# A change to a kernel

A Trainium2 kernel in raw Bass. Each change is traced through the code before it is run; then its result is given, and at the end why.

## The inputs

From the reference program:

~~~python
D_MODEL = 1024
BATCH = 1
SEQ = 512
DEPTH = 1
DEC_BATCH = 1
DEC_SEQ = 1024
PAST_LEN = 128
ATT_HEADS = 4
ATT_QK_DIM = 64
ATT_V_DIM = 2 * ATT_QK_DIM
ATT_WIDTH = ATT_HEADS * ATT_V_DIM
Q_BLOCK = 128
HG_HEADS = 4
HG_K = 128
HG_V = 128
HG_WIDTH = HG_HEADS * HG_V
HG_CHUNK = 64
MIX_WIDTH = ATT_WIDTH + HG_WIDTH
IN_SPLITS = (ATT_HEADS * 2 * ATT_QK_DIM, ATT_HEADS * 2 * ATT_QK_DIM, ATT_WIDTH,
             HG_HEADS * HG_K, HG_HEADS * HG_K, HG_HEADS * HG_K, HG_WIDTH, HG_WIDTH)
IN_WIDTH = sum(IN_SPLITS)
N_EXPERTS = 16
EC_CAPACITY = 2
EXPERT_FF = 1024
EPS = 1e-6
kernel_name = 'hybrid_diffattn_hgrn2_ec_encoder'
_drawn_inputs = setup_inputs
def setup_inputs(seed: int = 0) -> dict:
    key = jax.random.key(seed)
    ks = jax.random.split(key, 20)
    nrm = jax.random.normal
    f32 = jnp.float32
    return {
        'x_prompt': nrm(ks[0], (BATCH, SEQ, D_MODEL), f32),
        'x_sample': nrm(ks[1], (DEC_BATCH, DEC_SEQ, D_MODEL), f32),
        'norm_mix_g': 1.0 + 0.02 * nrm(ks[2], (DEPTH, D_MODEL), f32),
        'w_in': nrm(ks[3], (DEPTH, D_MODEL, IN_WIDTH), f32) * D_MODEL ** -0.5,
        'lambda_q1': 0.1 * nrm(ks[4], (DEPTH, ATT_QK_DIM), f32),
        'lambda_k1': 0.1 * nrm(ks[5], (DEPTH, ATT_QK_DIM), f32),
        'lambda_q2': 0.1 * nrm(ks[6], (DEPTH, ATT_QK_DIM), f32),
        'lambda_k2': 0.1 * nrm(ks[7], (DEPTH, ATT_QK_DIM), f32),
        'diff_subln_g': 1.0 + 0.02 * nrm(ks[8], (DEPTH, ATT_V_DIM), f32),
        'hgrn_lb': 0.5 * nrm(ks[9], (DEPTH, 2, HG_HEADS * HG_K), f32),
        'hgrn_norm_g': 1.0 + 0.02 * nrm(ks[10], (DEPTH, HG_V), f32),
        'w_out': nrm(ks[11], (DEPTH, MIX_WIDTH, D_MODEL), f32) * MIX_WIDTH ** -0.5,
        'norm_ffn_g': 1.0 + 0.02 * nrm(ks[12], (DEPTH, D_MODEL), f32),
        'w_router': nrm(ks[13], (DEPTH, D_MODEL, N_EXPERTS), f32) * D_MODEL ** -0.5,
        'w_gate': nrm(ks[14], (DEPTH, N_EXPERTS, D_MODEL, EXPERT_FF), f32) * D_MODEL ** -0.5,
        'w_up': nrm(ks[15], (DEPTH, N_EXPERTS, D_MODEL, EXPERT_FF), f32) * D_MODEL ** -0.5,
        'w_down': nrm(ks[16], (DEPTH, N_EXPERTS, EXPERT_FF, D_MODEL), f32) * EXPERT_FF ** -0.5,
        'final_norm_g': 1.0 + 0.02 * nrm(ks[17], (D_MODEL,), f32),
    }
def setup_inputs(seed=0):
    import zlib
    import numpy as np
    out = dict(_drawn_inputs(seed))
    spreads = {}
    factors = {'lambda_k1': 3.092,
     'lambda_q2': 3.058,
     'diff_subln_g': 4.29,
     'hgrn_norm_g': 4.728,
     'norm_ffn_g': 4.133,
     'final_norm_g': 2.872}
    for name, (base, spread) in spreads.items():
        noise = np.random.default_rng([zlib.crc32(name.encode()), seed]).standard_normal(out[name].shape)
        drawn = base * np.exp(spread * noise) if base else spread * noise
        out[name] = __import__('jax').numpy.asarray(drawn.astype(out[name].dtype))
    for name, factor in factors.items():
        out[name] = (out[name] * factor).astype(out[name].dtype)
    return out
~~~

## The kernel

This version passes the check below. Parts that the changes do not touch are left out, as marked.

~~~python
import itertools
from contextlib import ExitStack, contextmanager
from dataclasses import dataclass
import numpy as np
import concourse.bass as bass
from concourse import mybir
F32 = mybir.dt.float32
F32R = mybir.dt.float32r
I32 = mybir.dt.int32
U32 = mybir.dt.uint32
ALU = mybir.AluOpType
ACT = mybir.ActivationFunctionType
# ... lines 13 to 16 left out
BLK = 512
BC = BLK // P
HEADS = 4
QK = 64
T_SAMPLE, T_PROMPT = 1024, 512
N_TOK = T_SAMPLE + T_PROMPT
COL_AQ, COL_AK, COL_AV, COL_HQ, COL_HFF, COL_HFB, COL_HI, COL_HG = range(0, 8 * BLK, BLK)
HALF = DT // 2
CUTS = 2
EXPERTS = 16
FF = 1024
FT = FF // P
CAP_SAMPLE, CAP_PROMPT = 2 * T_SAMPLE // EXPERTS, 2 * T_PROMPT // EXPERTS
SLOTS = CAP_PROMPT + CAP_SAMPLE
# ... lines 31 to 40 stand in the diff
    t = np.arange(32)[None, :]
    m = np.zeros((32, 12, 32), np.float32)
    m[:, 0] = m[:, 6] = s == t
    for k in range(1, 6):
        half = 1 << (k - 1)
        pair = (s // (2 * half) == t // (2 * half)) & (s // half != t // half)
        m[:, k] = pair & (s < t)
        m[:, 6 + k] = pair & (s > t)
    return np.tile(m, (4, 1, 1))
def distances():
    p = np.arange(P)[:, None]
    u = np.arange(2 * T_SAMPLE - P)[None, :]
    return -np.abs(p + T_SAMPLE - P - u).astype(np.float32)
class Line:
    def __init__(self, sem):
        self.sem, self.end = sem, 0
class Signal:
    def __init__(self, line, per, ahead=True, times=HEADS):
        self.sem, self.per = line.sem, per
        self.fresh = ahead and line.end == 0
        self.start = per if self.fresh else line.end
        line.end = self.start + times * per
# ... lines 63 to 66 left out
class Uses:
    def __init__(self, uses):
        self.uses = uses
    def before(self, i, name):
        n = [u[0] for u in self.uses].index(name)
        _, signal, k = self.uses[n - 1]
        return signal.sem, signal.at(i if n else i - 1, k)
@contextmanager
def semaphores(nc, prefix):
    made = {}
    def sem(name):
        if name not in made:
            made[name] = Line(nc.alloc_semaphore(f"{prefix}_{name}"))
        return made[name]
    yield sem
    nc.clear_and_free_semaphores([line.sem for line in made.values()])
    nc.all_engine_barrier()
class Carrier:
    def __init__(self, eng, cells, constant):
        self.eng, self.cells, self.constant, self.count = eng, cells, constant[:, 0:1], 0
    def __call__(self, part=slice(None)):
        n = self.count % self.cells.shape[-1]
        self.count += 1
        self.eng.tensor_tensor(self.cells[part, n:n + 1], self.constant[part, :], self.constant[part, :], ALU.add)
def keep_clock(pe, bank, ident, count):
    for _ in range(count):
        pe.matmul(bank[:, 0:P], ident[:], ident[:], start=True, stop=True)
class Rounds:
# ... lines 95 to 110 stand in the diff
        if n:
            dve.wait_ge(self.sem, n)
        if what == 0:
            dve.max(eight, table).then_inc(self.sem, 1)
        elif what == 1:
            dve.max_index(places, eight, table).then_inc(self.sem, 1)
        else:
            dve.match_replace(table, eight, table, -2.0).then_inc(self.sem, 1)
# ... lines 119 to 122 left out
def build(nc, x_s, x_p, g_mix, w_in, lq1, lk1, lq2, lk2, subln, lb_cols, hg_norm, w_out, g_ffn,
# ... lines 124 to 127 left out
    with ExitStack() as whole:
        keep = lambda name, shape, dt=F32: whole.enter_context(nc.sbuf_tensor(name, shape, dt))
        psum = whole.enter_context(nc.psum_tensor("psum", [P, 8 * BLK], F32))
        banks = [psum[:, b * BLK:(b + 1) * BLK] for b in range(8)]
        ident = keep("ident", [P, P])
        aff, aff_last = keep("aff", [CHOICE_ROWS, T_SAMPLE // 2]), keep("aff_last", [CHOICE_ROWS, HALF_P])
        shares, index = keep("shares", [CHOICE_ROWS, P]), keep("index", [CHOICE_ROWS, P], U32)
        index_cols, gate_cols = keep("index_cols", [P, 3, EXPERTS], I32), keep("gate_cols", [P, 2, EXPERTS])
        minus_half = keep("minus_half", [P, BC])
        with ExitStack() as mixer:
            mix(nc, mixer, x_s, x_p, g_mix, w_in, lq1, lk1, lq2, lk2, subln, lb_cols, hg_norm, w_out, g_ffn, w_router,
                masks_in, dist_in, ident_in, ident, minus_half, psum, banks, aff, aff_last, shares, index, index_cols, gate_cols, h2_dram, y_dram, turned_dram)
        with ExitStack() as ffn:
            experts(nc, ffn, w_gate, w_up, w_down, g_final, ident, minus_half, psum, banks, index_cols, gate_cols, h2_dram, y_dram, out_p, out_s)
class Constants:
    def __init__(self, nc, ctx, sem, ident, minus_half, aff, shares, ins):
        keep = lambda name, shape: ctx.enter_context(nc.sbuf_tensor(name, shape, F32))
        self.ins, self.ident, self.minus_half, self.aff, self.shares = ins, ident, minus_half, aff, shares
# ... lines 146 to 153 left out
        plain = lambda name: sem(name).sem
        self.ident_in, self.loaded, self.exps = plain("ident_in"), plain("loaded"), plain("const_exps")
        self.halved, self.filled, self.chain = plain("halved"), plain("filled"), plain("const_chain")
        self.FILLED, self.CHAINED = 2 * HEADS + 2, 9
    def load_ident(self, sp):
        sp.dma_start(self.ident[:], self.ins["ident"]).then_inc(self.ident_in, 16)
# ... lines 160 to 182 left out
    def vector(self, dve):
# ... lines 184 to 190 left out
        dve.tensor_tensor(lb_r[:], self.lb_raw[:], self.lb_raw[:], ALU.subtract).then_inc(chain, 1)
        dve.wait_ge(self.exps, 2)
        dve.scalar_tensor_tensor(self.neg_lam[:], self.lam_exp[:, 1:2], -LAM_INIT, self.lam_exp[:, 0:1],
                                 ALU.add, ALU.subtract).then_inc(chain, 1)
        dve.reciprocal(lb_r[:], lb_e[:]).then_inc(chain, 1)
        dve.tensor_scalar(att_g[:], att_g[:], 1.0 - LAM_INIT, None, ALU.mult).then_inc(chain, 1)
        dve.wait_ge(chain, 5)
        dve.tensor_tensor(lb_e[:], lb_e[:], lb_r[:], ALU.mult).then_inc(chain, 1)
        dve.wait_ge(chain, 7)
        dve.tensor_tensor(lb[:], lb_e[:], lb_e[:], ALU.subtract).then_inc(chain, 1)
        dve.wait_ge(chain, 8)
        dve.tensor_scalar(self.one_minus_lb[:], lb[:], -1.0, 1.0, ALU.mult, ALU.add).then_inc(chain, 1)
# ... lines 203 to 216 left out
def overlay(nc, ctx, size, layouts):
# ... lines 218 to 221 left out
    ctx.enter_context(nc.sbuf_tensor(f"held_{next(iter(layouts[0]))}", [P, size // 4], F32))
    return made
def mixer_memory(nc, ctx):
    sb = lambda name, shape, dt=F32: ctx.enter_context(nc.sbuf_tensor(name, shape, dt))
    s, p, o = Memory(), Memory(), Memory()
    T, TP, KB = T_SAMPLE, T_PROMPT, 1024
# ... lines 228 to 232 left out
    table = sb("table", [P, 2 * T - P])
# ... lines 234 to 243 left out
    of_s, of_p, of_o = overlay(nc, ctx, 64 * KB, (
# ... lines 245 to 257 left out
    of_s, of_p, of_o = overlay(nc, ctx, 32 * KB, (
# ... lines 259 to 261 left out
    for m, of, end in ((s, of_s, ""), (p, of_p, "_p")):
# ... lines 263 to 277 left out
    for m, of, end in ((s, of_h, ""), (p, of_p_late, "_p")):
        m.gate, m.at = of[f"gate{end}"], of[f"at{end}"]
        m.fup = [of[f"fup{end}"][:, d, :] for d in range(2)]
    for m, of, end in ((s, of_a, ""), (p, of_p_late, "_p")):
# ... lines 282 to 292 left out
def normalise(sem, g, T, x, g_mix, consts, tiles, mem, before=None, turned_dram=None):
    NT = T // P
    signal = lambda name, per: Signal(sem(f"n_{name}"), per, ahead=False, times=1)
# ... lines 296 to 308 left out
    def tensor(pe):
        def body(step):
            kind, t = step
            if kind == "turn":
# ... lines 313 to 315 left out
                for b in range(2):
                    if t >= len(tiles):
                        read = hi_done if before else lo_done
                        pe.wait_ge(read.sem, read.at(0, 2 * (t - len(tiles)) + b))
# ... lines 320 to 348 left out
    def vector(dve):
        def body(step):
            kind, t = step
            if kind == "square":
                dve.wait_ge(squared.sem, squared.at(0, t))
                dve.tensor_scalar(ms[:, t:t + 1], ss[:, t:t + 1], 1.0 / D, EPS, ALU.mult, ALU.add).then_inc(summed.sem, 1)
            elif kind == "scale":
# ... lines 356 to 360 left out
                dve.scalar_tensor_tensor(mem.h[t % H][:], mem.xt[t][:], rstd[:, t:t + 1], mem.g_row[:],
                                         ALU.mult, ALU.mult).then_inc(scaled.sem, 1)
            elif kind == "split" and not before:
                for b in range(2):
                    dve.wait_ge(hi_done.sem, hi_done.at(0, 2 * t + b))
                    part = (slice(None), slice(4 * b, 4 * b + 4), slice(t * P, (t + 1) * P))
                    dve.tensor_tensor(mem.hT_lo[part], chunked(bank(t, b)), mem.hT_hi[part].bitcast(F32),
                                      ALU.subtract).then_inc(lo_done.sem, 1)
# ... lines 369 to 381 left out
    of = lambda tile, q: tile[:, 2 * q:2 * q + 2, :]
# ... lines 383 to 406 left out
class Projection:
    def __init__(self, sem, T, cols, ring, by_dve, banks, w_in, mem, before=None, rows=None):
        self.by_block = before is None
        self.cols, self.ring, self.mem, self.banks, self.before, self.rows = cols, ring, mem, banks, before, rows
# ... lines 411 to 487 left out
    def piece(self, n):
        u, b, part = n // (CUTS * self.NB), n // CUTS % self.NB, n % CUTS
        steps = [("unit", u, b, part)]
# ... lines 491 to 497 left out
def beside(slots, proj, lead=0):
    pieces = CUTS * proj.units * proj.NB
    out, done, passed = [("split", 0)], 0, 0
    counted = lambda step: weight(step, proj.NB)
    total = sum(map(counted, slots))
    for step in slots:
# ... lines 504 to 508 left out
        done = upto
# ... lines 510 to 521 left out
def spread(host, filler, counted):
    total = sum(map(counted, host))
    out, done, passed = [], 0, 0
    for step in host:
# ... lines 526 to 529 left out
        done = upto
# ... lines 531 to 541 left out
def mix(nc, ctx, x_s, x_p, g_mix, w_in, lq1, lk1, lq2, lk2, subln, lb_cols, hg_norm, w_out, g_ffn, w_router,
        masks_in, dist_in, ident_in, ident, minus_half, psum, banks, aff, aff_last, shares, index, index_cols, gate_cols, h2_dram, y_dram, turned_dram):
    sem = ctx.enter_context(semaphores(nc, "m"))
# ... lines 545 to 548 left out
    mem_s.pairs = [psum[:, 0:2 * BLK], psum[:, 2 * BLK:4 * BLK]]
# ... lines 550 to 566 left out
    for step, of in in_last.items():
        at = joined[1].index(("h", step)) + 1
# ... lines 569 to 579 left out
        elif step[1] not in (0, 11):
# ... lines 581 to 587 left out
    done = [of for steps in at_tile.values() for of in steps] + begun
# ... lines 589 to 599 left out
        def heads(body, steps, units, then=None, lone_steps={}, other=tile):
# ... lines 601 to 614 left out
        for kind, step in first_tiles:
# ... lines 616 to 620 left out
        for kind, step in opening:
# ... lines 622 to 649 left out
        for kind, step in ending:
# ... lines 651 to 656 left out
    with nc.Block() as block:
        @block.sync
        def _(sp):
# ... lines 660 to 664 left out
            begin, loads = h_s.loads
# ... lines 666 to 670 left out
            load, _ = n_p.loads
# ... lines 672 to 679 left out
        def _(pe):
# ... lines 681 to 683 left out
        def _(act):
# ... lines 685 to 687 left out
        def _(dve):
# ... lines 689 to 691 left out
        def _(pool):
# ... lines 693 to 695 left out
def hgrn(sem, g, T, w_in, masks_in, consts, banks, mem, after, rows):
    plain, sem = sem, lambda name: plain(f"h_{name}")
    NT, NB = T // P, T // BLK
    ident, lb, one_minus_lb, hg_g, carried, minus_half = (
        consts.ident, consts.lb, consts.one_minus_lb, consts.hg_g, consts.carried, consts.minus_half)
    X, FAR, TURN = banks[0:4], banks[4], banks[5]
# ... lines 702 to 708 left out
    added = Signal(sem("added"), 2 * NB)
# ... lines 710 to 720 left out
    mean = Signal(sem("mean"), NB)
# ... lines 722 to 745 left out
    for s in range(4):
        uses = []
        for step in slots:
# ... lines 749 to 754 left out
            if step[0] == "state" and ds_bank(*step[1:]) == s:
                d, b = step[1:]
                done = min((b + 1) * BC, NT - 1) if d == 0 else min((NB - b) * BC, NT - 1)
# ... lines 758 to 776 left out
        at = T // 2 - (T >> (k - 1))
# ... lines 778 to 800 left out
    def tensor(pe):
        start_signals(pe, [proj.summed, v_turned, *level_read, k_turned, added, o_summed, o_turned])
        def body(step, i, j):
# ... lines 804 to 814 left out
            elif kind == "level":
                k = step[1]
                to = level_bank(k)
# ... lines 818 to 949 left out
    def vector(dve):
# ... lines 951 to 971 left out
        def body(step, i, j):
# ... lines 973 to 992 left out
            elif kind == "level":
# ... lines 994 to 1003 left out
                if k < 6:
                    to = mem.diag if k == 0 else mem.masked[k % 2]
# ... lines 1006 to 1012 left out
                if k == 6:
                    dve.wait_ge(summed_up.sem, summed_up.at(i, 4))
                    both = by_tile(mem.diag)
                    dve.tensor_tensor(mem.masked[0][:, 0:NT * 32].rearrange("p (w t) -> p w t", t=32), both[:, :, 0, :],
                                      both[:, :, 1, :], ALU.add).then_inc(summed_up.sem, 1)
            elif kind == "state":
# ... lines 1019 to 1022 left out
                add = X[ds_bank(d, b)]
                for n in (range(BC) if d == 0 else reversed(range(BC))):
                    w = b * BC + n
                    event, to = (w, w + 1) if d == 0 else (NT - 1 - w, w - 1)
# ... lines 1027 to 1109 left out
def attention(sem, g, T, w_in, dist_in, consts, banks, mem, before):
    plain, sem = sem, lambda name: plain(f"a_{name}")
    NT, NB = T // P, T // BLK
    ident, slope_cols, neg_lam, att_g, carried, minus_half = (
# ... lines 1114 to 1138 left out
    last = proj.units * NB
# ... lines 1140 to 1182 left out
    first = [("pieces", n) for n in range(last)]
    first[4 * NB:4 * NB] = [("take", 0), ("take", 1)]
    first = beside_at(first, proj)
# ... lines 1186 to 1188 left out
    def apart(step):
# ... lines 1190 to 1206 left out
    low = small[:, 3, :]
# ... lines 1208 to 1287 left out
    def scalar(act):
        start_signals(act, [proj.hi, proj.land_act, k_first, q_first, v_rows, exped, w_rows, squared])
        def body(step, i, j):
# ... lines 1291 to 1293 left out
            elif kind == "land":
# ... lines 1295 to 1302 left out
                for b in range(NB):
                    act.wait_ge(proj.summed.sem, proj.summed.at(j, (2 * n + 1) * NB + b))
                    to, of = mem.land[n][:, b * BLK:(b + 1) * BLK], proj.banks[proj.bank_of(n, b)]
                    act.copy(to, of).then_inc(proj.land_act.sem, 1)
# ... lines 1307 to 1346 left out
    def vector(dve):
        carry = Carrier(dve, carried[0], minus_half)
        start_signals(dve, [proj.lo, slopes, taken, biased, ratio, weighed, scales, rescaled, normed, mixed])
        def body(step, i, j):
# ... lines 1351 to 1374 left out
            elif kind == "scores":
# ... lines 1376 to 1381 left out
                dve.tensor_tensor_reduce(out=scores[m][:, 0:T], in0=psum, in1=mem.dist[:, at:at + T],
                                         scale=slope_now, scalar=BIG, op0=ALU.add, op1=ALU.min,
                                         accum_out=low[:, m:m + 1]).then_inc(biased.sem, 1)
            elif kind == "weigh":
# ... lines 1386 to 1394 left out
                dve.tensor_scalar(cross[:, 1:2], cross[:, 0:1], row_sum[:, 0, q:q + 1], neg_lam[:, 0:1],
                                  ALU.mult, ALU.mult).then_inc(ratio.sem, 1)
                dve.wait_ge(ratio.sem, ratio.at(i, 3 * t + 2))
                dve.wait_ge(w_turned.sem, w_turned.at(i, NB * (t - 2) + NB - 1))
                dve.scalar_tensor_tensor(weights[t % 2][:, 0:T], probs[t % 2][1][:, 0:T], cross[:, 1:2],
                                         probs[t % 2][0][:, 0:T], ALU.mult, ALU.add).then_inc(weighed.sem, 1)
            elif kind == "mean":
# ... lines 1402 to 1407 left out
                dve.tensor_tensor(ms[:, 0:BC], ss[:, 0:BC], inv[:, 0:BC], ALU.mult).then_inc(scales.sem, 1)
                dve.wait_ge(scales.sem, scales.at(i, 4 * b + 1))
                dve.tensor_tensor(ms[:, 4:4 + BC], ms[:, 0:BC], inv[:, 0:BC], ALU.mult).then_inc(scales.sem, 1)
                dve.wait_ge(scales.sem, scales.at(i, 4 * b + 2))
                dve.tensor_scalar(ms[:, 8:8 + BC], ms[:, 4:4 + BC], 1.0 / P, EPS, ALU.mult,
                                  ALU.add).then_inc(scales.sem, 1)
            elif kind == "norm":
                b = step[1]
                dve.wait_ge(powed.sem, powed.at(i, b))
                dve.tensor_tensor(rstd[:, 4:4 + BC], rstd[:, 0:BC], inv[:, 0:BC], ALU.mult).then_inc(rescaled.sem, 1)
                dve.wait_ge(rescaled.sem, rescaled.at(i, b))
                dve.wait_ge(o_turned.sem, o_turned.at(i, b - 1))
                dve.tensor_tensor(mem.normed[:], chunked(OUT),
                                  rstd[:, 4:4 + BC].unsqueeze(2).to_broadcast([P, BC, P]),
                                  ALU.mult).then_inc(normed.sem, 1)
            elif kind == "mix":
# ... lines 1424 to 1426 left out
                dve.tensor_scalar(out, TURN[:].unsqueeze(1), att_g[:, 0:1], None, ALU.mult).then_inc(mixed.sem, 1)
        return body
    def gpsimd(pool):
        start_signals(pool, [powed])
        def body(step, i, j):
            kind = step[0]
            if kind == "mean":
# ... lines 1434 to 1441 left out
def project_out(sem, xs, w_out, g_ffn, w_router, consts, banks, mem, aff, aff_last, shares, index, index_cols, gate_cols, h2_dram, y_dram, rows, before_h, before):
    NT = N_TOK // P
    ident, minus_half = consts.ident, consts.minus_half
    plain = lambda name: sem(f"o_{name}").sem
    w_in = [plain(f"w_in{s}") for s in range(len(mem.raw))]
    x_in = [plain(f"x_in{s}") for s in range(2)]
    g_in, r_in = plain("g_in"), plain("r_in")
    w_hi, w_lo = plain("w_hi"), plain("w_lo")
    m_hi, m_lo, m_used = plain("m_hi"), plain("m_lo"), plain("m_used")
    added, squared, mean, powed, normed = (plain(s) for s in ("added", "squared", "mean", "powed", "normed"))
    y_out, h_out = [plain(f"y_out{s}") for s in range(2)], [plain(f"h_out{s}") for s in range(2)]
    turned, h_turned, logits = plain("turned"), plain("h_turned"), plain("logits")
    highest, exped, inverse, shared, shares_turned, placed = (plain(s) for s in ("highest", "exped", "inverse", "shared", "shares_turned", "placed"))
    chosen = Rounds(plain("chosen"), aff, aff_last, shares, index)
    xr, x1, h2 = mem.xr, mem.x1, mem.h2
    small = mem.small
    ss, ms, rstd, top, total, inv = (small[:, n, :] for n in range(6))
    e_row, a_row = small[:, 6, :], small[:, 7, :]
    chunked = lambda bank: bank[:].rearrange("p (n c) -> p n c", c=P)
    SUMS, TURNS, LOGITS, TURNED = (banks[6:8], banks[0:2]), banks[2:4], banks[4], banks[5]
    x_of = lambda t: xs[0][t * P:(t + 1) * P, :] if t < T_SAMPLE // P else xs[1][t * P - T_SAMPLE:(t + 1) * P - T_SAMPLE, :]
    def mixed_half(u):
        tile, half = u // 2, 1 - u % 2
        return mem.mixT[tile][:, half * HALF:(half + 1) * HALF, :]
    one, two, three = (slice(first, first + EXPERTS) for first in GROUPS)
    every, low, high = slice(None), slice(0, CAP_PROMPT), slice(CAP_PROMPT, P)
    best, index_f, back_shares, back_index, apart, later = (
# ... lines 1469 to 1476 stand in the diff
        if t >= NT - 2:
            at -= 2
            return aff_last[first:first + EXPERTS, at * P:(at + 1) * P]
        return aff[first:first + EXPERTS, at * P:(at + 1) * P]
    order = [5, 6, 7, 4, *range(HALF)]
    slot = [2, 2, 2, 2, 0, 1, 2, 0]
    in_heads = {("level", 0): [("fetch", 0)], ("level", 3): [("weights", 0)], ("level", 5): [("fetch", 1)],
                ("level", 7): [("weights", 1)], ("state", 0, 0): [("fetch", 2)], ("o", 0): [("weights", 2)]}
    in_last = {("start",): [("fetch", 3)], ("level", 3): [("weights", 3)]}
    early = in_heads, in_last
    beside = {("exp", 0, 1): [("split", 0)], ("weigh", 0): [("split", 1)], ("pieces", 1): [("sum", 0, 0)],
              ("pieces", 2): [("sum", 0, 1)], ("weigh", 1): [("weights", 4), ("weights", 5)], ("pieces", 3): [("sum", 0, 2)],
              ("weigh", 2): [("weights", 6), ("weights", 7)], ("turn", 2, 0): [("sum", 0, 3)],
# ... lines 1490 to 1522 stand in the diff
        sp.dma_start(mem.router[:], w_router).then_inc(r_in, 16)
    def late_loads(sp):
        for held in (before.signals["taken"], before.signals["v_turned"]):
            sp.wait_ge(held.sem, held.last(HEADS - 1))
        for n in range(HALF, DT):
            earlier = slot[:n].count(slot[n])
            if earlier:
                sp.wait_ge(w_lo, n - slot[:n][::-1].index(slot[n]))
            load(sp, n)
        for t in range(NT + 1):
            if t < NT:
                if t == 1:
                    sp.wait_ge(before.signals["scored"].sem, before.signals["scored"].last(HEADS - 1))
                if t >= 2:
                    sp.wait_ge(added, 2 * (t - 1))
# ... lines 1538 to 1540 left out
            if t:
                at = (t - 1) * P
                sp.wait_ge(added, 2 * t)
# ... lines 1544 to 1549 left out
    def tensor(pe):
        def body(step):
            kind, t = step[0:2]
            if kind == "sum":
                u = 2 * t + step[2] // 2
                if step[2] == 0:
# ... lines 1556 to 1559 left out
                    else:
                        pe.wait_ge(added, 2 * (t - 1))
                if step[2] % 2 == 0:
                    pe.wait_ge(m_lo, u + 1)
                for at in range(2 * step[2], 2 * step[2] + 2):
# ... lines 1565 to 1567 left out
                    for h in range(2):
                        out = SUMS[t % 2][h][:]
# ... lines 1570 to 1575 left out
            elif kind == "turn":
                pe.wait_ge(normed, t + 1)
                for b in range(2):
                    if t:
                        pe.wait_ge(h_turned, 2 * (t - 1) + b + 1)
                    for n in range(4):
                        at = (4 * b + n) * P
                        mm = pe.transpose(TURNS[b][:, n * P:(n + 1) * P], h2[t % 2][:, at:at + P], ident[:])
                    mm.then_inc(turned, 1)
            elif kind == "top":
                if t == 0:
                    pe.wait_ge(r_in, 16)
                pe.wait_ge(h_turned, 2 * (t + 1))
                if t:
                    pe.wait_ge(exped, t)
                else:
                    pe.wait_ge(before.signals["mixed"].sem, before.signals["mixed"].last(HEADS - 1))
                for n in range(DT):
# ... lines 1594 to 1609 stand in the diff
                for n, of in enumerate((index_f, best)):
                    mm = pe.transpose(SUMS[t][n][:, 0:EXPERTS], of[rows, :], ident[rows, rows])
                mm.then_inc(columns_turned, 1)
        return body
    def scalar(act):
        def body(step):
            kind, t = step[0:2]
            if kind == "split":
                u = t
                if u < 2:
# ... lines 1620 to 1627 left out
            elif kind == "weights":
                n = t
                act.wait_ge(w_in[slot[n]], 16 * (slot[:n].count(slot[n]) + 1))
                if n == 0:
                    act.wait_ge(rows.sem, rows.last(0))
# ... lines 1633 to 1637 left out
            elif kind == "turn":
# ... lines 1639 to 1643 left out
            elif kind == "square":
                act.wait_ge(added, 2 * t + 2)
# ... lines 1646 to 1649 left out
                act.activation(mem.junk[:], x1[t % 2][:], ACT.Square, accum_out=ss[:, t:t + 1]).then_inc(squared, 1)
            elif kind == "route":
                act.wait_ge(highest, t + 1)
                if t:
                    act.wait_ge(shared, t)
                act.activation(e_row, LOGITS[:, 0:EXPERTS], ACT.Exp, bias=top[:, t:t + 1],
                               accum_out=total[:, t:t + 1]).then_inc(exped, 1)
            elif kind == "place":
# ... lines 1658 to 1664 stand in the diff
        def body(step):
            kind, t = step[0:2]
            if kind == "mean":
# ... lines 1668 to 1677 stand in the diff
                pool.tensor_tensor(mem.w_lo[:, u % 2, :, :], mixed_half(u),
                                  mem.w_hi[:, u % 2, :, :].bitcast(F32), ALU.subtract).then_inc(m_lo, 1)
        return body
    def vector(dve):
        def body(step):
            kind, t = step[0:2]
            if kind == "weights":
                n = t
                dve.wait_ge(w_hi, n + 1)
                dve.tensor_tensor(mem.wo_lo[order[n]], mem.raw[slot[n]][:], mem.wo_hi[order[n]].bitcast(F32),
                                  ALU.subtract).then_inc(w_lo, 1)
            elif kind == "rows":
# ... lines 1690 to 1694 left out
                for h in range(2):
                    part = slice(h * BLK, (h + 1) * BLK)
                    dve.tensor_tensor(x1[t % 2][:, part], SUMS[t % 2][h][:], xr[t % 2][:, part],
                                      ALU.add).then_inc(added, 1)
            elif kind == "mean":
                dve.wait_ge(squared, t + 1)
                dve.tensor_scalar(ms[:, t:t + 1], ss[:, t:t + 1], 1.0 / D, EPS, ALU.mult, ALU.add).then_inc(mean, 1)
            elif kind == "norm":
# ... lines 1703 to 1708 left out
                dve.scalar_tensor_tensor(h2[t % 2][:], x1[t % 2][:], rstd[:, t:t + 1], mem.g_row[:], ALU.mult,
                                         ALU.mult).then_inc(normed, 1)
            elif kind == "top":
                dve.wait_ge(logits, t + 1)
                dve.tensor_reduce(top[:, t:t + 1], LOGITS[:, 0:EXPERTS], AX_X, ALU.max, negate=True).then_inc(highest, 1)
            elif kind == "route":
                dve.wait_ge(exped, t + 1)
                dve.reciprocal(inv[:, t:t + 1], total[:, t:t + 1]).then_inc(inverse, 1)
                dve.wait_ge(inverse, t + 1)
                if t:
                    dve.wait_ge(shares_turned, t)
                dve.tensor_scalar(a_row, e_row, inv[:, t:t + 1], None, ALU.mult).then_inc(shared, 1)
            elif kind == "choose":
# ... lines 1722 to 1757 stand in the diff
    RAW, PARTS, PAIRS, UNITS = 8, 4, EXPERTS // 2, 3 * DT
    Q = DT // 2
    LATE, SLOTS_Y, NT = 4, 4, N_TOK // P
    FIRST_LATE = EXPERTS - LATE
    LOOPED = FIRST_LATE // 2
    of_tiles = [16, 19, 22, 25, 28, 40, 43, 46, 49, 52, 71, 73]
    of_late = [(66, 67), (75, 76), (90, 91)]
    with ExitStack() as c:
        sem = c.enter_context(semaphores(nc, "e"))
        sb = lambda name, shape, dt=F32: c.enter_context(nc.sbuf_tensor(name, shape, dt))
# ... lines 1768 to 1788 left out
        when = {**{q: u for q, u in enumerate(of_tiles)}, **{NT + 2 * f + part: us[part] for f, us in enumerate(of_late) for part in range(2)}}
        in_turn = sorted(when, key=lambda q: when[q]) + [NT + 2 * LATE - 1, NT + 2 * LATE - 2]
        rank = {q: n + 1 for n, q in enumerate(in_turn)}
        beside = lambda u, later: [q for q in in_turn if when.get(q) == u - later]
# ... lines 1793 to 1810 left out
        gathered = Signal(sem("gathered"), 32 + 16, ahead=False)
        scattered = Signal(sem("scattered"), 2 * 32, ahead=False)
        written = Signal(sem("written"), 2)
        plain = lambda name: sem(name).sem
        y_in, y_out = [plain(f"y_in{s}") for s in range(SLOTS_Y)], [plain(f"y_out{s}") for s in range(SLOTS_Y)]
        late_in, late_out = ([[plain(f"{name}{n}_{part}") for part in range(2)] for n in range(2)] for name in ("late_in", "late_out"))
        g_in, squared, mean, powed, normed, last_sum = (plain(s) for s in ("g_in", "squared", "mean", "powed", "normed", "last_sum"))
        def half(p, stage):
            first = (p + {"gate": 0, "up": 1, "down": 0, "turn": 1}[stage]) % 2
            return banks[4 * first:4 * first + 4]
        def pair_of_banks(p, stage, b):
            first = 4 * ((p + {"gate": 0, "up": 1}[stage]) % 2) + 2 * b
            both = psum[:, first * BLK:(first + 2) * BLK].rearrange("p (n c) -> p n c", c=BLK)
# ... lines 1824 to 1826 left out
        def pair_steps(i, late, last):
# ... lines 1828 to 1830 left out
            for p in range(2):
                for n in range(UNITS):
                    ahead = n + PARTS - 1
# ... lines 1834 to 1865 left out
        with nc.Block() as block:
            @block.sync
            def _(sp):
# ... lines 1869 to 1878 left out
                def store(t):
                    s = t % SLOTS_Y
                    to = out_s[t * P:(t + 1) * P, :] if t < T_SAMPLE // P else out_p[t * P - T_SAMPLE:(t + 1) * P - T_SAMPLE, :]
                    sp.wait_ge(normed, rank[t])
                    sp.dma_start(to, y[:, s, :]).then_inc(y_out[s], 16)
                def loads(i, late):
                    for p in range(2):
                        e = 2 * i + p if late else sp.snap(2 * i + p)
                        for n in range(UNITS):
# ... lines 1888 to 1891 left out
                            if n < 4 * Q:
# ... lines 1893 to 1895 left out
                                to = raw[:, s, :].rearrange("p (a f) -> p a f", f=BLK)
                            else:
                                at = (n - 4 * Q) * P
                                src, to = w_down[0, bass.ds(e, 1), at:at + P, :].rearrange("e p f -> p e f"), raw[:, s:s + 1, :]
                            sp.dma_start(to, src).then_inc(raw_in[s].sem, 16)
# ... lines 1901 to 1915 left out
            def _(pe):
                start_signals(pe, [used, turned])
                def body(kind, i, p, n=None):
# ... lines 1919 to 1931 left out
                    elif kind == "unit":
# ... lines 1933 to 1954 left out
                        else:
# ... lines 1956 to 1962 left out
                            both = hid_both[:, k, :]
                            for h in range(2):
                                u, v = (w[:, s, h * BLK:(h + 1) * BLK] for w in (w_hi, w_lo))
                                first, last = k == 0, k == FT - 1
# ... lines 1967 to 1974 left out
            def _(act):
                start_signals(act, [hi, x_hi_made, gate_first, up_first, silued, hid_hi_made, scaled_low, scaled_s])
                def body(kind, i, p, n=None):
# ... lines 1978 to 2014 left out
                    elif kind == "result":
# ... lines 2016 to 2018 left out
                        for h in range(2):
                            act.activation(low_rows[:, h * BLK:(h + 1) * BLK], half(p, "down")[h][CAP_PROMPT:P, :], ACT.Copy,
                                           scale=gate_cols[CAP_PROMPT:P, 0, bass.ds(2 * i + p, 1)]).then_inc(scaled_low.sem, 1)
# ... lines 2022 to 2024 left out
                    elif kind == "square":
# ... lines 2026 to 2035 left out
                        rows = rows_at(q)
# ... lines 2037 to 2047 left out
            def _(dve):
                start_signals(dve, [lo, x_lo_made, gate_sum, up_sum, product, hid_lo_made, scaled_p])
                def body(kind, i, p, n=None):
# ... lines 2051 to 2054 left out
                    elif kind == "turn":
                        for b, bank in enumerate(half((p - 1) % 2, "turn")):
                            dve.wait_ge(x_hi_made.sem, x_hi_made.at(i, 4 * p + b))
                            tiles = slice(2 * b, 2 * b + 2)
# ... lines 2059 to 2061 left out
                    elif kind == "gate":
                        for b in range(2):
                            e = 4 * p + 2 * n + b
                            part = silu[:, 2 * (e % 4):2 * (e % 4) + 2, :]
                            second = pair_of_banks(p, "gate", b)[1]
                            dve.wait_ge(gate_first.sem, gate_first.at(i, e))
                            dve.tensor_tensor(part, part, second, ALU.add).then_inc(gate_sum.sem, 1)
                    elif kind == "up":
                        for b in range(2):
                            e = 4 * p + 2 * n + b
                            part = hid[:, 2 * (e % 4):2 * (e % 4) + 2, :]
                            second = pair_of_banks(p, "up", b)[1]
# ... lines 2074 to 2097 left out
                    elif kind == "norm":
                        rows = rows_at(n)
# ... lines 2100 to 2104 left out
                    elif kind == "last":
                        of_p, of_s = in_turn[-2:]
# ... lines 2107 to 2128 left out
            def _(pool):
# ... lines 2130 to 2171 left out
                def put(f, parts=(0, 1)):
# ... lines 2173 to 2177 left out
                    for part in parts:
                        rows, to, of = of_parts[part]
# ... lines 2180 to 2184 left out
                def late_steps(f):
                    begin, end = (0 if f == 0 else f * UNITS + 5), (f + 1) * UNITS + 5
# ... lines 2187 to 2211 left out
def kernel(**inputs):
# ... lines 2213 to 2229 left out
    out_p = nc.dram_tensor("out_prompt", (T_PROMPT, D), F32, kind="ExternalOutput").ap()
    out_s = nc.dram_tensor("out_sample", (T_SAMPLE, D), F32, kind="ExternalOutput").ap()
# ... lines 2232 to 2234 left out
~~~

## The check

Each version is built for the chip and then run in the instruction-level simulator with its race detector on. The run must end, and the outputs must be finite and agree with the reference within bounds. A version can fail by a data race, a semaphore race, a deadlock, NaN or inf, wrong values, a read of memory that it has not written, or a refusal by the build. The simulator fills memory that was never written with NaN and refuses most reads of bytes that still belong to an earlier tile.

## Change 1, to the kernel above

~~~diff
--- before.py
+++ after.py
@@ -31,10 +31,10 @@
 EPS = 1e-6
 LAM_INIT = 0.2
 TOP = 8
-GROUPS = [0, 96, 64]
+GROUPS = [0, 32, 64]
 HALF_S, HALF_P = T_SAMPLE // 2, T_PROMPT // 2
 LAST, FIRST = slice(0, CAP_PROMPT), slice(CAP_PROMPT, 2 * CAP_PROMPT)
-CHOICE_ROWS = 112
+CHOICE_ROWS = 80
 BIG = 3.0e38
 def level_masks():
     s = np.arange(32)[:, None]
@@ -95,16 +95,15 @@
     def __init__(self, sem, table, table_last, shares, index):
         self.sem, self.shares, self.index = sem, shares, index
         rows = lambda first, end: slice(GROUPS[first], GROUPS[end] + EXPERTS)
-        one, two, three, both = rows(0, 0), rows(1, 1), rows(2, 2), rows(2, 1)
+        pair, every, three = rows(0, 1), rows(0, 2), rows(2, 2)
         of_s, of_p = CAP_SAMPLE // TOP, CAP_PROMPT // TOP
-        first = [(one, table[one, :], r * TOP) for r in range(of_s)]
-        second = [(two, table[two, :], r * TOP) for r in range(of_s - of_p)]
-        joint = [(both, table[both, :], r * TOP) for r in range(of_s - of_p, of_s)]
+        paired = [(pair, table[pair, :], r * TOP) for r in range(of_s - of_p)]
+        joint = [(every, table[every, :], r * TOP) for r in range(of_s - of_p, of_s)]
         last = [(three, table_last[three, :], r * TOP) for r in range(of_p)]
-        self.steps = [(*group, what) for group in first + second + joint + last for what in range(3)]
-        counts = [3 * len(group) for group in (first, second, joint, last)]
-        self.ends = [sum(counts[:n + 1]) for n in range(4)]
-        self.placed_before = dict(zip([0, *self.ends], (BC, 2 * BC, 2 * BC + 2, 3 * BC)))
+        self.steps = [(*group, what) for group in paired + joint + last for what in range(3)]
+        counts = [3 * len(group) for group in (paired, joint, last)]
+        self.ends = [sum(counts[:n + 1]) for n in range(3)]
+        self.placed_before = dict(zip([0, *self.ends], (2 * BC, 2 * BC + 2, 3 * BC)))
     def step(self, dve, n):
         rows, table, column, what = self.steps[n]
         eight, places = (t[rows, column:column + TOP] for t in (self.shares, self.index))
@@ -1469,8 +1468,8 @@
         mem.merging[0:CHOICE_ROWS, n, :] for n in range(6))
     lists = (((one, slice(0, P)), shares[one, 0:P], back_shares[one, :], HALF_S, ((one, every),)),
              ((three, low), shares[three, FIRST], shares[three, LAST][:, ::-1], HALF_P, ((three, low), (three, high))))
-    backed, merged, columns_turned, columns = (plain(s) for s in ("backed", "merged", "columns_turned", "columns"))
-    MERGED = 5
+    backed, merged_s, merged_p, columns_turned, columns = (
+        plain(s) for s in ("backed", "merged_s", "merged_p", "columns_turned", "columns"))
     def rows_of(t):
         group, at = divmod(t, BC)
         first = GROUPS[group]
@@ -1490,33 +1489,43 @@
               ("weigh", 3): [("split", 2), ("split", 3)], ("out", 2): [("sum", 1, 0)], ("piece", 9): [("sum", 1, 1)],
               ("pieces", 5): [("rows", 0), ("sum", 1, 2), ("sum", 1, 3)]}
     tiles = []
-    each = chosen.ends[0] // BC
-    for t in range(NT + 1):
-        choices = iter([("choose", n) for n in range((t - BC - 1) * each, (t - BC) * each)] if BC < t < NT else [])
-        some = lambda n: itertools.islice(choices, n)
+    pairs, joint, last = chosen.ends
+    choices = iter([("choose", n) for n in range(last)])
+    choose = lambda n: list(itertools.islice(choices, n))
+    BEHIND = {2 * BC: (2, 1, 8, 1, 1), 2 * BC + 1: (2, 1, 7, 1, 0), 2 * BC + 2: (2, 1, 8, 1, 1), NT - 1: (2, 1, 6, 1, 1)}
+    assert sum(sum(BEHIND[t]) for t in (2 * BC, 2 * BC + 1)) <= pairs and sum(map(sum, BEHIND.values())) == joint
+    for t in range(NT + 2):
+        behind, ahead = (BEHIND.get(n, (0,) * 5) for n in (t, t - 1))
         if t + 1 < NT:
             tiles.append(("split", 2 * t + 2))
         if t < NT:
-            tiles += [("sum", t, 0), ("sum", t, 1)]
-        if t >= 2:
-            tiles.append(("place", t - 2))
-        if t:
+            tiles.append(("sum", t, 0))
+        if t == 2:
+            tiles.append(("turn", 0))
+        if t < NT:
+            tiles.append(("sum", t, 1))
+        if t == 2:
+            tiles += [("top", 0), ("route", 0)]
+        if 1 < t <= NT:
             tiles.append(("turn", t - 1))
         if t < NT:
-            tiles += [("sum", t, 2), ("sum", t, 3), ("rows", t)]
+            tiles.append(("sum", t, 2))
+        if t == 2:
+            tiles.append(("place", 0))
+        if 1 < t <= NT:
+            tiles += [("top", t - 1), *choose(ahead[3]), ("route", t - 1), *choose(ahead[4])]
+        if t < NT:
+            tiles.append(("sum", t, 3))
+        if 1 < t <= NT:
+            tiles.append(("place", t - 1))
+        if t < NT:
+            tiles.append(("rows", t))
         if t + 1 < NT:
             tiles.append(("split", 2 * t + 3))
         if t < NT:
-            tiles += [("square", t), *some(2), ("mean", t), *some(1), ("norm", t)]
-        if t:
-            tiles += [("top", t - 1), *some(1), ("route", t - 1)]
-        tiles += choices
+            tiles += [("square", t), *choose(behind[0]), ("mean", t), *choose(behind[1]), ("norm", t), *choose(behind[2])]
     tiles = [step for step in tiles if not any(step in steps for steps in beside.values())]
-    tiles.append(("place", NT - 1))
-    _, _, joint, last = chosen.ends
-    rest = lambda begin, end: [("choose", n) for n in range(begin, end)]
-    tiles += rest((NT - BC - 1) * each, joint) + [("back", 0)] + rest(joint, joint + TOP) + [("merge", 0)]
-    tiles += rest(joint + TOP, last) + [("merge", 1)]
+    tiles += [("back", 0), ("merge", 0), *choices, ("merge", 1)]
     def load(sp, n):
         sp.dma_start(mem.raw[slot[n]][:], w_out[0, order[n] * P:(order[n] + 1) * P, :]).then_inc(w_in[slot[n]], 16)
     def early_loads(sp):
@@ -1594,16 +1603,16 @@
                     mm = pe.matmul(LOGITS[:, 0:EXPERTS], mem.h2T[:, n, :], mem.router[:, n, :], start=(n == 0),
                                    stop=(n == DT - 1))
                 mm.then_inc(logits, 1)
-                if t == NT - 2:
-                    pe.wait_ge(added, 2 * (NT - 1))
-                    keep_clock(pe, SUMS[NT % 2][0], ident, 16)
             elif kind == "place":
                 pe.wait_ge(shared, t + 1)
                 if t:
                     pe.wait_ge(placed, t)
                 pe.transpose(TURNED[0:EXPERTS, 0:P], a_row, ident[:]).then_inc(shares_turned, 1)
+                if t == NT - 2:
+                    pe.wait_ge(added, 2 * (NT - 1))
+                    keep_clock(pe, SUMS[NT % 2][0], ident, 16)
             elif kind == "merge":
-                pe.wait_ge(merged, MERGED + 8 * t)
+                pe.wait_ge((merged_s, merged_p)[t], (5, 8)[t])
                 if t == 0:
                     pe.wait_ge(added, 2 * NT)
                 rows = (one, three)[t]
@@ -1658,7 +1667,7 @@
                 act.wait_ge(shares_turned, t + 1)
                 act.copy(rows_of(t), TURNED[0:EXPERTS, 0:P]).then_inc(placed, 1)
             elif kind == "back":
-                act.wait_ge(chosen.sem, chosen.ends[2])
+                act.wait_ge(chosen.sem, chosen.ends[1])
                 act.copy(back_shares[one, :], shares[two, 0:P][:, ::-1]).then_inc(backed, 1)
         return body
     def gpsimd(pool):
@@ -1668,10 +1677,21 @@
                 pool.wait_ge(mean, t + 1)
                 pool.tensor_tensor(rstd[:, t:t + 1], ms[:, t:t + 1], minus_half[:, 0:1], ALU.pow).then_inc(powed, 1)
             elif kind == "back":
-                pool.wait_ge(chosen.sem, chosen.ends[2])
+                pool.wait_ge(chosen.sem, chosen.ends[1])
                 pool.tensor_copy(back_index[one, :], index[two, 0:P][:, ::-1]).then_inc(backed, 1)
                 pool.tensor_copy(index_f[one, :], index[one, 0:P]).then_inc(backed, 1)
                 pool.tensor_copy(index_f[three, low], index[three, FIRST]).then_inc(backed, 1)
+            elif kind == "merge" and t == 0:
+                pool.wait_ge(backed, 4)
+                at, first, second, before, ((to, _),) = lists[0]
+                pool.tensor_tensor(later[at], second, first, ALU.is_gt).then_inc(merged_s, 1)
+                pool.scalar_tensor_tensor(apart[at], back_index[at], float(before), index_f[at], ALU.add,
+                                          ALU.subtract).then_inc(merged_s, 1)
+                pool.tensor_tensor(best[to], first, second, ALU.max).then_inc(merged_s, 1)
+                pool.wait_ge(merged_s, 2)
+                pool.tensor_tensor(apart[at], apart[at], later[at], ALU.mult).then_inc(merged_s, 1)
+                pool.wait_ge(merged_s, 4)
+                pool.tensor_tensor(index_f[to], index_f[at], apart[at], ALU.add).then_inc(merged_s, 1)
             elif kind == "split":
                 u = t
                 pool.wait_ge(m_hi, u + 1)
@@ -1722,36 +1742,30 @@
                 if t in chosen.placed_before:
                     dve.wait_ge(placed, chosen.placed_before[t])
                 chosen.step(dve, t)
-            elif kind == "merge":
+            elif kind == "merge" and t == 1:
                 dve.wait_ge(backed, 4)
-                done = 0 if t == 0 else MERGED
-                if t:
-                    dve.wait_ge(chosen.sem, chosen.ends[3])
-                    dve.wait_ge(columns_turned, 1)
-                    dve.tensor_copy(back_index[three, low], index[three, LAST][:, ::-1]).then_inc(merged, 1)
-                    done += 1
-                    dve.wait_ge(merged, done)
-                at, first, second, before, results = lists[t]
-                dve.tensor_tensor(later[at], second, first, ALU.is_gt).then_inc(merged, 1)
+                dve.wait_ge(chosen.sem, chosen.ends[2])
+                dve.tensor_copy(back_index[three, low], index[three, LAST][:, ::-1]).then_inc(merged_p, 1)
+                at, first, second, before, results = lists[1]
+                dve.tensor_tensor(later[at], second, first, ALU.is_gt).then_inc(merged_p, 1)
+                dve.wait_ge(merged_p, 1)
                 dve.scalar_tensor_tensor(apart[at], back_index[at], float(before), index_f[at], ALU.add,
-                                         ALU.subtract).then_inc(merged, 1)
+                                         ALU.subtract).then_inc(merged_p, 1)
                 for to in results:
-                    dve.tensor_tensor(best[to], first, second, ALU.max).then_inc(merged, 1)
-                dve.wait_ge(merged, done + 2)
-                dve.tensor_tensor(apart[at], apart[at], later[at], ALU.mult).then_inc(merged, 1)
-                done += 3 + len(results)
-                dve.wait_ge(merged, done)
+                    dve.tensor_tensor(best[to], first, second, ALU.max).then_inc(merged_p, 1)
+                dve.wait_ge(merged_p, 3)
+                dve.tensor_tensor(apart[at], apart[at], later[at], ALU.mult).then_inc(merged_p, 1)
+                dve.wait_ge(merged_p, 4 + len(results))
                 for to in reversed(results):
-                    dve.tensor_tensor(index_f[to], index_f[at], apart[at], ALU.add).then_inc(merged, 1)
-                dve.wait_ge(columns_turned, t + 1)
+                    dve.tensor_tensor(index_f[to], index_f[at], apart[at], ALU.add).then_inc(merged_p, 1)
                 of = slice(0, EXPERTS)
-                if t:
-                    dve.tensor_scalar(index_cols[:, 0, :], SUMS[t][0][:, of], float(T_SAMPLE), None, ALU.add).then_inc(columns, 1)
-                else:
-                    dve.tensor_copy(index_cols[:, 1, :], SUMS[t][0][:, of]).then_inc(columns, 1)
-                dve.tensor_copy(gate_cols[:, 1 - t, :], SUMS[t][1][:, of]).then_inc(columns, 1)
-                if t:
-                    dve.tensor_copy(index_cols[:, 2, :], SUMS[t][0][:, of]).then_inc(columns, 1)
+                dve.wait_ge(columns_turned, 1)
+                dve.tensor_copy(index_cols[:, 1, :], SUMS[0][0][:, of]).then_inc(columns, 1)
+                dve.tensor_copy(gate_cols[:, 1, :], SUMS[0][1][:, of]).then_inc(columns, 1)
+                dve.wait_ge(columns_turned, 2)
+                dve.tensor_scalar(index_cols[:, 0, :], SUMS[1][0][:, of], float(T_SAMPLE), None, ALU.add).then_inc(columns, 1)
+                dve.tensor_copy(index_cols[:, 2, :], SUMS[1][0][:, of]).then_inc(columns, 1)
+                dve.tensor_copy(gate_cols[:, 0, :], SUMS[1][1][:, of]).then_inc(columns, 1)
         return body
     return Heads(None, (early, beside, tiles), (early_loads, late_loads), tensor, scalar, vector, gpsimd, {})
 def experts(nc, ctx, w_gate, w_up, w_down, g_final, ident, minus_half, psum, banks, index_cols, gate_cols, h2_dram, y_dram, out_p, out_s):
~~~

### Trace

1. The diff in order.
 - `GROUPS` becomes [0, 32, 64] and `CHOICE_ROWS` 80. This resizes `aff`, `aff_last`, `shares`, `index` and the `merging` slices.
 - `Rounds` has three phases: `paired`, `joint`, `last`.
 - Semaphore `merged` splits into `merged_s` and `merged_p`.
 - The `tiles` list is rebuilt around `BEHIND`.
 - `keep_clock` (bank 6) moves from PE `top` to PE `place`.
 - PE `merge` waits on the new semaphores, and ACT/Pool `back` waits on `ends[1]`.
 - The sample merge moves to Pool. DVE keeps the prompt merge and all the column copies.

2. Phases. `of_s` = 16 and `of_p` = 8. `paired` is r = 0..7 on rows 0:48, `joint` is r = 8..15 on rows 0:80, and `last` is r = 0..7 on rows 64:80 of `aff_last`. Counts are 24, 24, 24 and ends are 24, 48, 72. Group three gets columns 64..127 in `joint`, which is `FIRST`, and 0..63 in `last`, which is `LAST`. Groups one and two get all 128 picks by count 48. All start partitions are 0 or 64.

3. Are gap rows 16:32 and 48:64 of `aff` written before `dve.max` reads rows 0:48? The passing version read rows 64:112, with its own gap 80:96 and with columns 256..511 of group three, which no placement writes. `FILLED = 2 * HEADS + 2` and `Constants` taking `aff` and `shares` point to a fill. The fill's lines are left out, so its row range is not visible. No printed line limits it to part of the rows, and `shares`/`index` gaps are outputs of the rounds themselves.

4. `BEHIND` sums are 13, 11, 13, 11. The first two make 24 <= `pairs`, and all four make 48 == `joint`, so both asserts hold. `choices` runs over 72 numbers in order, and `list` consumes it in the order of emission.

5. Placement waits are {0: 8, 24: 10, 48: 12}. Trip t=8 emits `place 7` before `square 8`, then choose 0..10. Trip 9 emits 11, 12, then 13..22. Trip 10 emits 23 between `top 9` and `route 9`, then `place 9`, `rows 10`, `square 10` and choose 24 onwards, so `placed` 10 is reachable. Trip 11 emits 35, 36 and then 37..45; trip 12 emits 46 and 47, and `place 11`. Choose 48 needs `placed` 12, which ACT reaches without anything later on DVE. Trip 13 emits nothing.

6. Can DVE's in-place `match_replace` collide with ACT's `act.copy(rows_of(t), ...)`? During `paired`, tiles 8 and 9 go to rows 64:80 while DVE uses 0:48. During `joint`, tiles 10 and 11 go to `aff_last`. The partitions or tensors are disjoint.

7. Opening trips. At t=1 no turn is issued. At t=2 PE runs `sum 2 0`, `turn 0`, `sum 2 1`, `top 0`, `turn 1`, `sum 2 2`, `place 0`, `top 1`, `sum 2 3`, `place 1`. ACT starts with `split 6`, whose wait line is left out; with slots `u % 2` it would need u=4 finished by `sum 2 1`. PE gets there without ACT's `turn 0`, as PE `turn 0` waits only on `normed` 1. PE `turn 1` waits for `h_turned` 1 and 2, from ACT `turn 0`. PE `top 1` waits `exped` 1, from ACT `route 0`, fed by DVE `top 0`. DVE `route 1` waits `shares_turned` 1, issued by `place 0` before it. `place 1` waits `shared` 2 and `placed` 1. No cycle appears.

8. Middle trip t=5: PE does `turn 4` (needs `h_turned` up to 8, from `turn 3`), `sum 5 2`, `top 4` (`h_turned` 10, `exped` 4), `sum 5 3`, `place 4` (`shared` 5, `placed` 4). ACT `route 4` needs `highest` 5 and `shared` 4. `e_row` and `a_row` are therefore released before being overwritten. `h2[t % 2]` is rewritten by `norm 5` only after `turn 3` and `turn 4` stand earlier in the list; its exact wait is among omitted lines, but the moved turns never fall behind the norm that reuses their slot.

9. `keep_clock` at `place 10` waits `added` 22, which is `rows 10`. It writes bank 6 while `sum 11` uses banks 0 and 1. The next bank 6 writer is PE `merge 0`, on the same engine; matmuls complete in program order.

10. Back and sample merge. `back` waits 48, when both sample lists and `FIRST` are final. Four `backed` increments come from ACT (1) and Pool (3), and Pool waits for all 4, which also orders its own copies across Q7 cores, something the Trainium skill's GPSIMD page says program order does not do. `merged_s` reaches 1 (`later`), 2 (`apart`), 3 (`best`); wait 2, multiply 4; wait 4, add 5. PE waits 5 and `added` 24.

11. Does `((to, _),) = lists[0]` unpack wrongly? Results is `((one, every),)`, so `to` becomes the slice `one`, not the pair. `best[one]` and `index_f[one]` are still [16, 128], the same region. The local name `before` hides the parameter inside Pool's body, but the branches printed there never use `before.signals`.

12. Is the Pool code legal? All operands are SBUF, and the integer lists were already converted by `tensor_copy` to fp32. Pool `tensor_tensor` is used elsewhere. `pool.scalar_tensor_tensor` has no printed precedent; the Trainium skill does not say it is refused.

13. Prompt merge. `merged_p`: copy 1, `later` 2, `apart` 3, two `best` 4 and 5, multiply 6, two adds 7 and 8. The wait for 1 covers `back_index`, 3 covers `apart` and `later`, 6 covers the multiply. PE waits 8. `later` and `is_gt` inputs are ready because `chosen` 72 is awaited. Pool's merge works on rows 0:16 and DVE's on 64:80 of the shared scratch, so these are disjoint.

14. Columns. DVE waits `columns_turned` 1 and reads banks 6 and 7, while PE `merge 1` writes banks 0 and 1. It then waits 2. The five `columns` increments equal the old 2 + 3, and each destination plane matches the old one. During DVE's `last` rounds Pool reads `shares[one]`, rows which `last` never touches.

15. Forecast. No fault follows from the printed lines. The riskiest new access is Pool's read of `shares[one]` and `back_index[one]` beside DVE's `last` rounds, closed by `pool.wait_ge(backed, 4)` after `chosen.ends[1]`, and by `last` using only `three`. What remains open is the unseen fill of the gap rows and Pool's acceptance of `scalar_tensor_tensor`. A pass is expected.

Verdict before the run: it passes the check (chance of passing: 84 in 100).

### Result

The version was refused by the build.

~~~text
AssertionError: tensor_tensor on nc.gpsimd: is_gt with in0 dt.float32, in1 dt.float32 and out dt.float32 has no Pool-engine datapath: with a floating-point out the Pool engine runs only pow, or add, subtract and mult on floating-point inputs (neuron-cc: NCC_IBIR766 "the Pool engine only supports pow/add/subtract/mult for float TensorTensor", or NCC_IXCG966 / NCC_IXCG083 when in0 is a 32- or 64-bit integer); use nc.vector.tensor_tensor
  line 690, in mix: @block.gpsimd
  line 693, in _: program(pool, [[k.gpsimd(pool) for k in pair] for pair in ((n_s, n_p), (h_s, h_p), (a_s, a_p), (u_p,))],
  line 655, in program: tile(step)
  line 1687, in body: pool.tensor_tensor(later[at], second, first, ALU.is_gt).then_inc(merged_s, 1)
~~~

## Trying a fix

The message refuses `pool.tensor_tensor(later[at], second, first, ALU.is_gt)`: `in0`, `in1` and the output are float32, and for a floating-point output the Pool engine runs only `pow`, or `add`, `subtract` and `mult`. The change set this off by moving `merge 0` from DVE to Pool. Step 12 checked memory and dtypes, but not the operators. Three lines below, `ALU.max` into `best[to]` makes the same slip. The Pool `scalar_tensor_tensor` between them has no printed precedent, so it is likely another refusal. A repair has to supply the comparison, the maximum and the offset difference on an engine that has them. DVE ran exactly these three forms in the passing version. The dependent multiply and final add are legal on Pool and can stay there, beside the `last` rounds.

~~~diff
--- before.py
+++ after.py
@@ -1526,5 +1526,5 @@
             tiles += [("square", t), *choose(behind[0]), ("mean", t), *choose(behind[1]), ("norm", t), *choose(behind[2])]
     tiles = [step for step in tiles if not any(step in steps for steps in beside.values())]
-    tiles += [("back", 0), ("merge", 0), *choices, ("merge", 1)]
+    tiles += [("back", 0), *choose(TOP), ("merge", 0), *choices, ("merge", 1)]
     def load(sp, n):
         sp.dma_start(mem.raw[slot[n]][:], w_out[0, order[n] * P:(order[n] + 1) * P, :]).then_inc(w_in[slot[n]], 16)
@@ -1683,11 +1683,6 @@
                 pool.tensor_copy(index_f[three, low], index[three, FIRST]).then_inc(backed, 1)
             elif kind == "merge" and t == 0:
-                pool.wait_ge(backed, 4)
-                at, first, second, before, ((to, _),) = lists[0]
-                pool.tensor_tensor(later[at], second, first, ALU.is_gt).then_inc(merged_s, 1)
-                pool.scalar_tensor_tensor(apart[at], back_index[at], float(before), index_f[at], ALU.add,
-                                          ALU.subtract).then_inc(merged_s, 1)
-                pool.tensor_tensor(best[to], first, second, ALU.max).then_inc(merged_s, 1)
-                pool.wait_ge(merged_s, 2)
+                at, _, _, _, ((to, _),) = lists[0]
+                pool.wait_ge(merged_s, 3)
                 pool.tensor_tensor(apart[at], apart[at], later[at], ALU.mult).then_inc(merged_s, 1)
                 pool.wait_ge(merged_s, 4)
@@ -1743,4 +1738,11 @@
                     dve.wait_ge(placed, chosen.placed_before[t])
                 chosen.step(dve, t)
+            elif kind == "merge" and t == 0:
+                dve.wait_ge(backed, 4)
+                at, first, second, before, ((to, _),) = lists[0]
+                dve.tensor_tensor(later[at], second, first, ALU.is_gt).then_inc(merged_s, 1)
+                dve.scalar_tensor_tensor(apart[at], back_index[at], float(before), index_f[at], ALU.add,
+                                         ALU.subtract).then_inc(merged_s, 1)
+                dve.tensor_tensor(best[to], first, second, ALU.max).then_inc(merged_s, 1)
             elif kind == "merge" and t == 1:
                 dve.wait_ge(backed, 4)
~~~

Pool keeps only float `mult` and `add`, which the message allows. DVE raises `merged_s` to 3 after `backed` 4; Pool waits for 3, then raises it to 4 and 5, so PE's wait for 5 covers `best[one]` and `index_f[one]`. Eight choices run before `merge 0`, all on group three. No cycle follows from the printed waits. The refusal came before the run, so the gap-row fill, the omitted waits of the early turns and the new `BEHIND` order remain untested. Chance of passing: 77 in 100.

The patched version passed the check.

The run confirms that the build accepts Pool's float `ALU.mult` and `ALU.add`, and that the counts and values hold in the simulator; the patched version was not run on a chip. The fill of the gap rows stays among the left-out lines; the run shows only that the check reported no read of memory not written. Whether Pool accepts `scalar_tensor_tensor` stays open, as the patch removed it untested. The patch cures the fault for the check. It gives up three of the five moved instructions, which stand on DVE again behind `dve.wait_ge(backed, 4)`, among the `last` choices.

## Why change 1 failed

The rule comes from the message: which ALU operations Pool runs in a `tensor_tensor` depends on the dtypes of the output and the inputs. The assertion fires while the instruction is being recorded, so no semaphore order matters. Before the change the whole merge stood on `dve`, where the comparison and the maximum passed the check.

On a chip. The build refuses this version, so no program exists and nothing reaches a chip.

The trace in hindsight. Step 12 went wrong. It asked "Is the Pool code legal?" and answered with "Pool `tensor_tensor` is used elsewhere", so it checked the instruction name and not the ALU operation.

The Pool `tensor_tensor` lines printed from before the change use `ALU.pow` for `rstd` and `ALU.subtract` for `mem.w_lo`. Neither is a precedent for `ALU.is_gt` or `ALU.max`. Listing the five moved instructions with their operations would have shown that `mult` and `add` have none there either. The list gives only an open question for each operation. The message answers it by admitting `mult` and `add` and leaving out the other two, and the patched version's run bears out the two that it admits.

Step 15 kept open the fill of the gap rows and `scalar_tensor_tensor`, a neighbour of the line refused, but not the operations of `tensor_tensor`, and named a data access as the riskiest point. Its forecast of a pass was wrong.

The counts recheck: `BEHIND` sums of 13, 11, 13 and 11, ends of 24, 48 and 72, and `merged_p` reaching 8. The patched version passed with all of them unchanged.

To carry over. When elementwise work moves from `nc.vector` to `nc.gpsimd`, check each instruction's ALU operation together with its dtypes against what Pool runs. A printed `pool.tensor_tensor` with `pow` or `subtract` says nothing about `is_gt` or `max`.
